# A change to a kernel

A Trainium2 kernel in raw Bass. Each change is traced through the code before it is run; then its result is given, and at the end why.

## The inputs

From the reference program:

~~~python
D_MODEL = 1024
BATCH = 1
SEQ = 256
DEPTH = 2
ROPE_THETA = 500000.0
NORM_EPS = 1e-6
LN_EPS = 1e-5
Q_BLOCK = 128
N_EVEN = (DEPTH + 1) // 2
N_ODD = DEPTH // 2
A_WIDTH = D_MODEL // 2
A_QK_DIM = 64
A_HEADS = A_WIDTH // (2 * A_QK_DIM)
A_V_DIM = 2 * A_QK_DIM
A_ROT = A_QK_DIM // 4
B_WIDTH = D_MODEL // 2
B_GROUPS = 4
B_GROUP_CH = B_WIDTH // B_GROUPS
B_CHUNK = 128
EVEN_IN = 3 * A_WIDTH + 2 * B_WIDTH
C_WIDTH = D_MODEL // 2
C_WINDOWS = (2, 4, 8, 16)
C_GROUPS = len(C_WINDOWS)
C_GROUP_CH = C_WIDTH // C_GROUPS
D_HEADS = 8
D_NOPE = 64
D_ROPE = 32
D_V = 64
D_Q_RANK = 384
D_KV_RANK = 256
D_WIDTH = D_HEADS * D_V
ODD_IN = C_WIDTH + D_Q_RANK + D_KV_RANK + D_ROPE
FFN_DENSE = 2816
N_EXPERTS = 8
TOP_K = 2
FFN_EXPERT = 3584
kernel_name = "hybrid_diffattn_sgu_pool_mla_moe"
~~~

The reference program's inputs, by name, type and shape:

~~~text
x: float32 [1, 256, 1024]
norm_mix_even: float32 [1, 1024]
w_in_even: float32 [1, 1024, 2560]
lam_q1: float32 [1, 64]
lam_k1: float32 [1, 64]
lam_q2: float32 [1, 64]
lam_k2: float32 [1, 64]
subln_g: float32 [1, 128]
sgu_ln_g: float32 [1, 512]
sgu_ln_b: float32 [1, 512]
sgu_w: float32 [1, 4, 128, 128]
sgu_b: float32 [1, 4, 128]
w_out_even: float32 [1, 1024, 1024]
norm_ffn_even: float32 [1, 1024]
ffn_wg: float32 [1, 1024, 2816]
ffn_wu: float32 [1, 1024, 2816]
ffn_wd: float32 [1, 2816, 1024]
norm_mix_odd: float32 [1, 1024]
w_in_odd: float32 [1, 1024, 1184]
pool_w: float32 [1, 4, 128, 128]
pool_scale: float32 [1, 512]
q_norm_g: float32 [1, 384]
w_uq: float32 [1, 384, 768]
kv_norm_g: float32 [1, 256]
w_ukv: float32 [1, 256, 1024]
w_out_odd: float32 [1, 1024, 1024]
norm_ffn_odd: float32 [1, 1024]
router: float32 [1, 1024, 8]
moe_wg: float32 [1, 8, 1024, 3584]
moe_wu: float32 [1, 8, 1024, 3584]
moe_wd: float32 [1, 8, 3584, 1024]
final_norm: float32 [1024]
~~~

## The kernel

This version passes the check below. Parts that the changes do not touch are left out, as marked.

~~~python
import math
from contextlib import ExitStack
import numpy as np
import concourse.bass as bass
from concourse import mybir
F32 = mybir.dt.float32
F32R = mybir.dt.float32r
I32 = mybir.dt.int32
ALU = mybir.AluOpType
ACT = mybir.ActivationFunctionType
AX = mybir.AxisListType
P = 128
D = 1024
S = 256
T = S // P
KC = D // P
NORM_EPS = 1e-6
LN_EPS = 1e-5
MAPS = 8
A_HEADS, A_QK, A_HALF = 4, 64, 8
D_QK, D_NOPE, D_HALF, D_V = 96, 64, 16, 64
A_SCALE = A_QK ** -0.5
D_SCALE = D_QK ** -0.5
# ... lines 24 to 40 left out
def constants():
# ... lines 42 to 60 left out
    bands = np.concatenate([band[:P], band[P:, :, P:]], axis=2)
    return table, np.ascontiguousarray(bands)
# ... lines 63 to 70 left out
def trunk(nc, A, consts_d, bands_d, out):
# ... lines 72 to 117 left out
    quanta = [(u, k) for u, unit in enumerate(units) for k in range(unit.quanta)]
    RING1, RING2, NQ = 4, 7, 4
    ORDER = []
    for f in range(FB):
        ORDER += [("gate", f), ("up", f)]
        if f:
            ORDER.append(("down", f - 1))
    ORDER.append(("down", FB - 1))
    UI = len(ORDER)
    QI = 4 * UI
    AHEAD = 2 * NQ
    assert UI % RING2 == 0 and QI % NQ == 0 and U1 % RING1 == 0
    pos_of = {o: n for n, o in enumerate(ORDER)}
# ... lines 131 to 137 stand in the diff
    for name, k in (("norm_mix_even", KC), ("norm_ffn_even", KC), ("norm_mix_odd", KC), ("norm_ffn_odd", KC),
                    ("q_norm_g", 3), ("kv_norm_g", 2), ("subln_g", 1)):
        GCOLS[name] = n
        n += k
    NG = n
    def first(name, i=0):
        return units[groups[name][i]].first
    def end(name, i=0):
        return units[groups[name][i]].first + units[groups[name][i]].quanta
    with ExitStack() as ctx:
        def sbuf(name, shape, dt=F32, on=ctx):
            return on.enter_context(nc.sbuf_tensor(name, [P] + list(shape), dt))
        def sem(name):
# ... lines 151 to 165 left out
        xt_hi = sbuf("xt_hi", [KC, S], F32R, on=turned)
        xt_lo = sbuf("xt_lo", [KC, S], F32R, on=turned)
# ... lines 168 to 181 left out
        qT = sbuf("qT", [MAPS, S], on=even)
        kT = sbuf("kT", [MAPS, S], on=even)
        e = sbuf("e", [MAPS, S], on=even)
        eT = sbuf("eT", [T, MAPS, P], on=even)
# ... lines 186 to 203 left out
        proj2 = sbuf("proj2", [T, 1184], on=odd)
        qT2 = sbuf("qT2", [MAPS, S], on=odd)
        kT2 = sbuf("kT2", [MAPS, S], on=odd)
        e2 = sbuf("e2", [MAPS, S], on=odd)
        eT2 = sbuf("eT2", [T, MAPS, P], on=odd)
        qf = sbuf("qf", [T, MAPS, D_QK], on=odd)
        kv = sbuf("kv", [T, MAPS, 2 * D_NOPE], on=odd)
        pool_w = sbuf("pool_w_sb", [4, P], on=odd)
        pool_s = sbuf("pool_s", [4], on=odd)
# ... lines 213 to 230 left out
        taken = [0]
        def small(*shape):
            a = taken[0]
            taken[0] += math.prod(shape)
            flat_part = xn[:, 1, a:taken[0]]
            if len(shape) == 2:
                return flat_part.rearrange("p (a b) -> p a b", a=shape[0])
            return flat_part.rearrange("p (a b c) -> p a b c", a=shape[0], b=shape[1])
        lg, top, rank, sel, gate, gtmp, place = (small(T, NE) for _ in range(7))
        cmp1, cmp2 = small(T, NE, NE), small(T, NE, NE)
        over, wts = small(4, NE), small(T, 4)
        rows, valid, more = small(T, ITEMS), small(T, ITEMS), small(T, 15)
        e_first = xn[:, 0, :].rearrange("p (m k) -> p m k", m=MAPS)
# ... lines 244 to 249 stand in the diff
        xs = nc.dram_tensor("xs", (ITEMS + 1, P, D), F32, kind="Internal").ap()
        def st(name, k=0, n=None):
            at, w = dict(SSQ=(0, 8), MS=(8, 8), ROOT=(16, 8), NEGMAX=(24, 8), ESUM=(32, 8), MAX=(40, 8), EINV=(48, 8),
                         SUM=(56, 2), NEGMU=(58, 2), VSQ=(60, 2), LDOT=(62, 2), LEXP=(64, 2), NLAM=(66, 1), TMP=(67, 1),
                         JUNK=(68, 1), MARK=(69, 1), LEFT=(70, 1), NEGMAX1=(72, 8), ESUM1=(80, 8),
                         EINV1=(88, 8), RSTD=(96, 2), LNBIAS=(98, 2), RSTDQK=(100, 4),
                         SUBC=(104, 1), TABLE=(105, 1))[name]
            return stats[:, at + k:at + k + (w if n is None else n)]
        def con(name):
            a, b = CONST[name]
            return table[:, a:b]
        ident = con("ident")
        def slot(s):
            return ring_a[:, s] if s < RING1 else ring_b[:, s - RING1]
        ident_in, const_in, x_in, lead_gain_in, grow_in, gain_in, even_in, bands_in, odd_in, rw_in = map(sem, (
            "ident_in", "const_in", "x_in", "lead_gain_in", "grow_in", "gain_in", "even_in", "bands_in", "odd_in", "rw_in"))
# ... lines 266 to 268 left out
        t_ready = [sem("t_ready0"), sem("t_ready1")]
        t_free = [sem("t_free0"), sem("t_free1")]
        t_head, evacuated, kv_first = map(sem, ("t_head", "evacuated", "kv_first"))
# ... lines 272 to 307 left out
        def filled(k):
            return t_ready[k % 2], k // 2 + 1
        def emptied(k):
            return t_free[k % 2], k // 2 + 1
        def fbank(k):
            return k % 2 if fills["mix_odd"] <= k < fills["mix_odd"] + 4 else 6 + k % 2
        EV = dict(q=1, k=2, vb=3, ub=4, v=5, cq=6, ckv=7, uq0=8, uq1=9, ukv0=10, ukv1=11, pool=12)
# ... lines 315 to 388 left out
        def _(pool):
            def gains(*parts):
                at = 0
                for v, w in parts:
                    pool.dma_start(gain[:, at:at + w], v.partition_broadcast(P)).then_inc(gain_in, 16)
                    at += w
# ... lines 395 to 401 left out
            pool.dma_start(rw[:, :, :], A["router"][0].rearrange("(c p) n -> p c n", p=P)).then_inc(rw_in, 16)
# ... lines 403 to 418 left out
            pool.dma_start(bands, bands_d).then_inc(bands_in, 16)
            pool.dma_start(pool_w[:, :, :], A["pool_w"][0].rearrange("g c d -> c g d")).then_inc(odd_in, 16)
            with nc.allow_non_contiguous_dma("512 words, once"):
                pool.dma_start(pool_s[:, :], A["pool_scale"][0].rearrange("(g d) -> d g", d=P)).then_inc(odd_in, 16)
# ... lines 423 to 450 left out
            def extras():
# ... lines 452 to 458 left out
                settle(g.tensor_tensor(one, over[:, 1, :].rearrange("p (u b) -> p u b", u=1).to_broadcast([P, EXTRA, NE]),
                                     nth, ALU.subtract))
# ... lines 461 to 472 left out
            def token_rows():
# ... lines 474 to 485 left out
                def larger(out_, x, y, n):
                    settle(g.tensor_tensor(d[:, :, 0:n], x, y, ALU.subtract))
# ... lines 488 to 499 left out
                settle(g.tensor_tensor(row_f[:, :, 0:1], row_f[:, :, 0:1], row_f[:, :, 1:2], ALU.subtract))
                g.tensor_scalar(row_of[:, :, :], row_f[:, :, :], -1.0, None, ALU.add).then_inc(rows_done, 1)
            def kept_gates():
                kept = NE - 1
                settle(g.memset(valid[:, :, kept:NE], 0.0))
                for n in range(2):
                    settle(g.tensor_tensor(valid[:, :, 0:kept], rows[:, :, 0:kept], row_f[:, :, n:n + 1].to_broadcast(
                        [P, T, kept]), ALU.subtract))
# ... lines 508 to 541 left out
        def _(act):
            split = [0]
            heads_made = [0]
            copy = nc.scalar.activation
# ... lines 546 to 550 left out
            def hi_upto(n):
                while split[0] < min(n, Q1):
                    q = split[0]
                    u, k = quanta[q]
                    w = units[u].quantum
                    if u == 0 and k < units[0].quanta - 1:
                        act.wait_ge(first_in[k], 16)
                    elif u == 0 or k == 0:
                        act.wait_ge(loaded[u % RING1], 16 * (u // RING1 + 1))
                    if q >= NQ:
                        act.wait_ge(q_used, q - NQ + 1)
                    copy(w_hi[:, q % NQ, 0:w], slot(u % RING1)[:, k * w:(k + 1) * w], ACT.Copy).then_inc(hi_done, 1)
                    split[0] += 1
            def norm_sums(srcs, junk):
                for c, src in enumerate(srcs):
                    copy(junk[c], src, ACT.Square, accum_out=st("SSQ", c, 1)).then_inc(ssq_done, 1)
            def half_sums(half, tiles=range(T), junk=xn):
                for t in tiles:
                    cols = slice(512 * half, 512 * half + 512)
                    copy(junk[:, t, cols], h[:, t, cols], ACT.Square,
                         accum_out=st("SSQ", 2 * half + t, 1)).then_inc(ssq_done, 1)
            def root(n, w, at=0):
                act.wait_ge(ms_done, n)
                copy(st("ROOT", at, w), st("MS", at, w), ACT.Sqrt).then_inc(root_done, 1)
            def head(name, f, dst, chunks=2, base=0, g=None, each=None):
# ... lines 576 to 579 left out
                if g is None:
                    ins = copy(dst[:, c0:c0 + chunks, :], src, ACT.Copy, scale=1.0 if each is None else each)
                else:
                    for c in range(chunks):
                        at = GCOLS[g] + 2 * f + c
                        ins = copy(dst[:, c0 + c, :], src[:, c, :], ACT.Copy, scale=gcol[:, at:at + 1])
                ins.then_inc(t_head, 1)
            def head_tile(name, t, each=1.0):
                k = fills[name] + t
                act.wait_ge(*filled(k))
                copy(xt_hi[:, 4:8, P * t:P * (t + 1)], ps[:, 6 + k % 2, :].rearrange("p (c s) -> p c s", c=4), ACT.Copy,
                     scale=each).then_inc(t_head, 1)
            def evac(k, dst, src):
                act.wait_ge(*filled(k))
                copy(dst, src, ACT.Copy).then_inc(t_free[k % 2], 1)
            def qk_even(name, f, to, w):
                k = fills[name] + f
                m = 2 * (f % 4)
                evac(k, to[0:w, m:m + 2, :], ps[0:w, 6 + k % 2, :].rearrange("p (m s) -> p m s", m=2))
            def exponentials(L, ee, qt, maps):
# ... lines 600 to 602 left out
                for m in maps:
                    ins = copy(mine[:, m, 0:w], mine[:, m, 0:w], ACT.Exp, bias=st(neg, m, 1), accum_out=st(total, m, 1))
                return ins
            act.wait_ge(ident_in, 16)
            copy(st("TABLE"), ident[:, 0:1], ACT.Copy)
            act.wait_ge(lead_gain_done, 1)
            for f in range(4):
                head("mix_even", f, xt_hi, g="norm_mix_even")
# ... lines 611 to 617 left out
            for t in range(T):
                ins = copy(proj[:, t, 0:512], ps[:, t, :], ACT.Copy, scale=st("RSTD", t, 1))
            ins.then_inc(evacuated, 1)
            hi_upto(end("k") + 2)
            k = fills["sgu_w"]
            evac(k, sgu_wT[:, :, :], ps[:, 6 + k % 2, :].rearrange("p (g q) -> p g q", g=4))
            hi_upto(end("k") + 3)
            act.wait_ge(q_used, end("k"))
            for t in range(T):
                ins = copy(proj[:, t, 512:1024], ps[:, 2 + t, :], ACT.Copy, scale=st("RSTD", t, 1))
            ins.then_inc(evacuated, 1)
# ... lines 629 to 634 left out
            for t in range(T):
                ins = copy(proj[:, t, 2048:2560], ps[:, t, :], ACT.Gelu_apprx_tanh, scale=st("RSTD", t, 1),
                           accum_out=st("SUM", t, 1))
            ins.then_inc(evacuated, 1)
            act.wait_ge(mu_done, 1)
            for t in range(T):
                copy(e[:, 2 * t:2 * t + 2, :], proj[:, t, 2048:2560].rearrange("p (a s) -> p a s", a=2),
# ... lines 642 to 646 left out
            copy(st("LEXP"), st("LDOT"), ACT.Exp).then_inc(lam_exp, 1)
# ... lines 648 to 652 left out
            for t in range(T):
                ins = copy(proj[:, t, 1536:2048], ps[:, 2 + t, :], ACT.Gelu_apprx_tanh, scale=st("RSTD", t, 1))
            ins.then_inc(evacuated, 1)
# ... lines 656 to 659 left out
            evac(k, eT[:, 0, 4:8, :], ps[:, 6 + k % 2, :].rearrange("p (m s) -> p m s", m=4))
# ... lines 661 to 667 left out
            for t in range(T):
                ins = copy(proj[:, t, 1024:1536], ps[:, t, :], ACT.Copy, scale=st("RSTD", t, 1))
            ins.then_inc(evacuated, 1)
# ... lines 671 to 673 left out
            evac(k, eT[:, 1, 0:4, :], ps[:, 6 + k % 2, :].rearrange("p (m s) -> p m s", m=4))
# ... lines 675 to 685 left out
            for f in range(2):
                head("ffn", f, xt_hi, g="norm_ffn_even")
# ... lines 688 to 691 left out
            for f in range(2, 4):
                head("ffn", f, xt_hi, g="norm_ffn_even")
            root(5, 2)
            for f, w in enumerate(widths):
# ... lines 696 to 700 left out
                copy(x, x, ACT.Silu).then_inc(fsilu, 1)
# ... lines 702 to 705 left out
                copy(f_hi[:, f % 2, 0:c, :], x, ACT.Copy).then_inc(f_head, 1)
# ... lines 707 to 709 left out
            for f in range(2):
                head("mix_odd", f, xt_hi, g="norm_mix_odd")
# ... lines 712 to 716 left out
            for f in range(2, 4):
                head("mix_odd", f, xt_hi, g="norm_mix_odd")
# ... lines 719 to 722 left out
            for t in range(T):
                ins = copy(proj2[:, t, 512:512 + CQ], ps[:, 2 + t, 0:CQ], ACT.Copy, scale=st("RSTD", t, 1))
            ins.then_inc(evacuated, 1)
            act.wait_ge(evacuated, EV["cq"])
            norm_sums([proj2[:, t, 512:512 + CQ] for t in range(T)], [qf_junk[:, t, 0:CQ] for t in range(T)])
# ... lines 728 to 732 left out
            for t in range(T):
                ins = copy(proj2[:, t, 896:1184], ps[:, 4 + t, 0:288], ACT.Copy, scale=st("RSTD", t, 1))
            ins.then_inc(evacuated, 1)
            act.wait_ge(evacuated, EV["ckv"])
            for t in range(T):
                copy(qf_junk[:, t, 0:CKV], proj2[:, t, 896:896 + CKV], ACT.Square,
# ... lines 739 to 746 left out
            for t in range(T):
                copy(qf[:, t, :, :].rearrange("p m d -> p (m d)"), flat[:, 1024 * t:1024 * t + 768], ACT.Copy,
                     scale=st("RSTDQK", t, 1)).then_inc(evacuated, 1)
            hi_upto(first("ukv") + 4)
            for t in range(T):
                act.wait_ge(*((kv_first, 1) if t == 0 else (q_used, end("ukv"))))
                src = flat[:, 2048 * (1 - t):2048 * (1 - t) + 1024].rearrange("p (m d) -> p m d", m=MAPS)
                copy(kf[:, t, :, 0:D_NOPE], src[:, :, 0:D_NOPE], ACT.Copy, scale=st("RSTDQK", 2 + t, 1))
                copy(kv[:, t, :, D_NOPE:2 * D_NOPE], src[:, :, D_NOPE:2 * D_NOPE], ACT.Copy,
                     scale=st("RSTDQK", 2 + t, 1)).then_inc(evacuated, 1)
            b = first("pool")
            hi_upto(b + 4)
            qk_even("qk_d", 0, qT2, D_QK)
            qk_even("qk_d", 2, qT2, D_QK)
            hi_upto(b + 5)
            act.wait_ge(xs_cleared, 16)
            qk_even("qk_d", 4, kT2, D_QK)
# ... lines 764 to 785 stand in the diff
            exponentials(1, e2, 1, range(4, 8)).then_inc(exped, 1)
            for f in range(0, 4, 2):
                k = fills["p1_d"] + f
                evac(k, eT2[:, f // 2, 4 * (f % 2):4 * (f % 2) + 4, :],
                     ps[:, 6 + k % 2, :].rearrange("p (m s) -> p m s", m=4))
            hi_upto(b + 7)
            head_tile("od", 0)
            hi_upto(b + 8)
            head_tile("od", 1)
            hi_upto(end("oo_att", 0) + 3)
            copy(st("TABLE"), ident[:, 0:1], ACT.Sqrt)
            act.wait_ge(h_done, 3)
            half_sums(0)
            hi_upto(Q1)
            evac(fills["router"], xT[:, 0:2, :], ps[:, 6 + fills["router"] % 2, :].rearrange("p (c s) -> p c s", c=2))
            act.wait_ge(h_done, 4)
            half_sums(1, (0,))
            k = fills["router"] + 2
            evac(k, xT[:, 4:6, :], ps[:, 6 + k % 2, :].rearrange("p (c s) -> p c s", c=2))
# ... lines 805 to 807 left out
            copy(wts[:, :, 1:2], wts[:, :, 0:1], ACT.Exp).then_inc(top_exp, 1)
            assert split[0] == Q1
            def expert_head(i, q):
# ... lines 811 to 815 left out
                nc.scalar.activation(w_hi[:, (Q1 + q) % NQ, 0:1024], slot(j % RING2)[:, 1024 * k:1024 * k + 1024],
                                     ACT.Copy).then_inc(hi_done, 1)
            def gathered_heads(n):
                act.wait_ge(gathered, 2 * (n + 1))
                nc.scalar.activation(xg_hi[:, :, :], ps[:, 0:2, :].rearrange("p b (c s) -> p (b c) s", s=P),
                                     ACT.Copy).then_inc(xg_head, 2)
            def first_heads(b):
                act.wait_ge(gathered, b + 1)
                nc.scalar.activation(xg_hi[:, 4 * b:4 * b + 4, :], ps[:, b, :].rearrange("p (c s) -> p c s", s=P),
                                     ACT.Copy).then_inc(xg_head, 1)
            def y_rows(i, half):
# ... lines 827 to 829 left out
                nc.scalar.activation(y_kept[:, 512 * half:512 * half + 512], ps[:, 4 + half, :],
                                     ACT.Copy).then_inc(y_out, 1)
            def y_heads(i):
                for n in range(PIECES):
# ... lines 834 to 837 left out
                    nc.scalar.activation(y_rows_out[:, piece_cols[n]], piece_of_y[n], ACT.Copy).then_inc(y_copied, 1)
            def item_heads(i, start, by_product):
# ... lines 840 to 846 left out
                def hT_heads(f):
                    act.wait_ge(hT_ready, FB * i + f + 1)
                    nc.scalar.activation(hT_hi[:, f % 2], ps[:, 7, :].rearrange("p (c s) -> p c s", c=4),
                                         ACT.Copy).then_inc(hT_head, 1)
                for f in range(FB):
# ... lines 852 to 854 left out
                    if by_product and f == 1:
                        act.wait_ge(pickT_ready, i - NE + 2)
                        nc.scalar.activation(pickT[:, :], ps[:, 6, 0:S], ACT.Copy).then_inc(pickT_done, 1)
# ... lines 858 to 877 left out
            copy(st("MARK"), ident[:, 0:1], ACT.Copy).then_inc(y_out, 1)
# ... lines 879 to 890 left out
            copy(st("TABLE"), ident[:, 0:1], ACT.Sqrt)
            y_heads(extra_count + NE - 1)
            for n in range(PIECES):
                for t in range(T):
                    act.wait_ge(last_added, T * n + t + 1)
                    copy(tokens[:, t, piece_cols[n]], h[:, t, piece_cols[n]], ACT.Square,
# ... lines 897 to 900 left out
            copy(xn[:, 1, :], xn[:, 1, :], ACT.Copy, scale=st("ROOT", 1, 1)).then_inc(out_ready1, 1)
        @block.vector
        def _(dve):
# ... lines 904 to 910 left out
            def lo_upto(n):
                while split[0] < min(n, Q1):
# ... lines 913 to 916 left out
                    v.tensor_tensor(w_lo[:, q % NQ, 0:w], slot(u % RING1)[:, k * w:(k + 1) * w],
                                    w_hi[:, q % NQ, 0:w].bitcast(F32), ALU.subtract).then_inc(lo_done, 1)
# ... lines 919 to 937 left out
            def rest(name, f, dst, chunks=2, base=0, g=None, each=None):
                k = fills[name] + f
                heads_seen[0] += 1
                dve.wait_ge(t_head, heads_seen[0])
                src = ps[:, fbank(k), 0:256 * chunks].rearrange("p (c s) -> p c s", c=chunks)
                hi, lo = (d[:, base + 2 * f:base + 2 * f + chunks, :] for d in dst)
                if g is not None:
                    for c in range(chunks):
                        at = GCOLS[g] + 2 * f + c
                        ins = v.scalar_tensor_tensor(out=lo[:, c, :], in0=src[:, c, :], scalar=gcol[:, at:at + 1],
                                                     in1=hi[:, c, :].bitcast(F32), op0=ALU.mult, op1=ALU.subtract)
                elif each is not None:
                    ins = v.scalar_tensor_tensor(out=lo, in0=src, scalar=each, in1=hi.bitcast(F32), op0=ALU.mult,
                                                 op1=ALU.subtract)
                else:
                    ins = v.tensor_tensor(lo, src, hi.bitcast(F32), ALU.subtract)
                ins.then_inc(t_free[k % 2], 1)
            def rest_tile(name, t, each=None):
                k = fills[name] + t
                heads_seen[0] += 1
                dve.wait_ge(t_head, heads_seen[0])
                src = ps[:, 6 + k % 2, :].rearrange("p (c s) -> p c s", c=4)
                hi, lo = (d[:, 4:8, P * t:P * (t + 1)] for d in (xt_hi, xt_lo))
                if each is None:
                    ins = v.tensor_tensor(lo, src, hi.bitcast(F32), ALU.subtract)
                else:
                    ins = v.scalar_tensor_tensor(out=lo, in0=src, scalar=each, in1=hi.bitcast(F32), op0=ALU.mult,
                                                 op1=ALU.subtract)
                ins.then_inc(t_free[k % 2], 1)
            def rope(x, tab, half, G, tmp):
# ... lines 968 to 975 left out
                v.tensor_tensor(x1, tmp[0], tmp[1], ALU.subtract)
# ... lines 977 to 981 left out
            def evac(k, dst, src):
                dve.wait_ge(*filled(k))
                v.tensor_copy(dst, src).then_inc(t_free[k % 2], 1)
            def qk_odd(name, f, to, w):
                k = fills[name] + f
                m = 2 * (f % 4)
                evac(k, to[0:w, m:m + 2, :], ps[0:w, 6 + k % 2, :].rearrange("p (m s) -> p m s", m=2))
            causal = con("causal").rearrange("p (u k) -> p u k", u=1).to_broadcast([P, MAPS, P])
            def scores0(L, scale, bank):
                dve.wait_ge(scored, 3 * L + 1)
                v.scalar_tensor_tensor(out=e_first, in0=ps[:, bank:bank + 2, :].rearrange("p b (m k) -> p (b m) k", k=P),
                                       scalar=scale, in1=causal, op0=ALU.mult, op1=ALU.add).then_inc(sc_read, 1)
# ... lines 994 to 996 left out
            def scores1(L, ee, scale, bank, half):
                dve.wait_ge(scored, 3 * L + 2 + half)
                sc = ps[:, bank:bank + 2, :].rearrange("p b (m k) -> p (b m) k", k=S)
                mine = ee[:, 4 * half:4 * half + 4, :]
                v.tensor_scalar(mine[:, :, 0:P], sc[:, :, 0:P], scale, None, ALU.mult)
                v.scalar_tensor_tensor(out=mine[:, :, P:S], in0=sc[:, :, P:S], scalar=scale, in1=causal[:, 0:4, :],
                                       op0=ALU.mult, op1=ALU.add).then_inc(sc_read, 1)
                dve.wait_ge(sc_read, 3 * L + 2 + half)
                ins = v.reduce_max(st("MAX", 4 * half, 4), mine, AX.X)
                if half:
                    link(ins)
                    v.tensor_scalar(st("NEGMAX1"), st("MAX"), -1.0, None, ALU.mult).then_inc(negmax, 1)
# ... lines 1009 to 1019 left out
            def wide(name, at, n, u):
                return st(name, at, n).rearrange("p (m u) -> p m u", u=1).to_broadcast([P, n, u])
            def residual(half, done, banks, scale=False):
                dve.wait_ge(q_used, done)
                for t in range(T):
                    hb = h[:, t, 512 * half:512 * half + 512]
                    src = ps[:, banks[t] + half * (banks[2]), :]
                    if scale:
# ... lines 1028 to 1031 left out
                ins.then_inc(down_added if scale else h_done, 1)
# ... lines 1033 to 1035 left out
            for f in range(4):
                rest("mix_even", f, (xt_hi, xt_lo), g="norm_mix_even")
# ... lines 1038 to 1042 left out
            at = GCOLS["subln_g"]
            v.tensor_scalar(st("SUBC"), gcol[:, at:at + 1], 1.0 - LAM_INIT, None, ALU.mult).then_inc(gains_done, 1)
# ... lines 1045 to 1047 left out
            for n in range(2):
                ins = v.tensor_tensor_reduce(out=lamj[:, n, :], in0=lamv[:, 2 * n, :], in1=lamv[:, 2 * n + 1, :], scale=1.0,
# ... lines 1050 to 1053 left out
            for b, name in enumerate(("q", "k")):
                lo_upto(end(name) + 4)
                dve.wait_ge(evacuated, EV[name])
# ... lines 1057 to 1063 left out
            dve.wait_ge(evacuated, EV["vb"])
# ... lines 1065 to 1073 left out
            scores1(0, e, A_SCALE, 4, 0)
            lo_upto(b + 6)
            scores1(0, e, A_SCALE, 4, 1)
            lo_upto(b + 7)
            dve.wait_ge(lam_exp, 1)
            link(v.tensor_tensor(st("NLAM"), st("LEXP", 1, 1), st("LEXP", 0, 1), ALU.subtract))
            link(v.tensor_scalar(st("NLAM"), st("NLAM"), LAM_INIT, None, ALU.subtract))
            combine(e_first, 0)
            lo_upto(end("ub") + 4)
            dve.wait_ge(evacuated, EV["ub"])
            for f in range(2):
                k = fills["mixed"] + f
                dve.wait_ge(*filled(k))
                for gr in range(4):
                    ub = proj[:, f, 1536 + P * gr:1536 + P * (gr + 1)]
                    ins = v.scalar_tensor_tensor(out=ub, in0=ps[:, 6 + k % 2, P * gr:P * (gr + 1)],
                                                 scalar=sgu_b[:, gr:gr + 1], in1=ub, op0=ALU.add, op1=ALU.mult)
                ins.then_inc(t_free[k % 2], 1)
# ... lines 1092 to 1099 left out
            evac(k, eT[:, 0, 0:4, :], ps[:, 6 + k % 2, :].rearrange("p (m s) -> p m s", m=4))
# ... lines 1101 to 1129 left out
            for f in range(2):
                rest("ffn", f, (xt_hi, xt_lo), g="norm_ffn_even")
            residual(1, end("oe_att", 1), (2, 0, 1))
            lo_upto(end("oe_att", 1) + 5)
            for f in range(2, 4):
                rest("ffn", f, (xt_hi, xt_lo), g="norm_ffn_even")
# ... lines 1136 to 1143 left out
            v.tensor_copy(rrow[:, :], ps[:, 6 + k % 2, 0:S]).then_inc(t_free[k % 2], 1)
            row = rrow[:, :].rearrange("p (u s) -> p u s", u=1)
            for f, w in enumerate(widths):
# ... lines 1147 to 1152 left out
                if f == 0:
                    dve.wait_ge(*emptied(fills["rrow"]))
# ... lines 1155 to 1161 left out
                v.tensor_tensor(f_lo[:, f % 2, 0:c, :], x, f_hi[:, f % 2, 0:c, :].bitcast(F32),
                                ALU.subtract).then_inc(f_done, 1)
            b = first("down", LAST)
            lo_upto(b + 4)
            residual(0, b + 1, (4, 6, 1), scale=True)
            for f in range(2):
                rest("mix_odd", f, (xt_hi, xt_lo), g="norm_mix_odd")
            lo_upto(b + 5)
            residual(1, b + 2, (4, 6, 1), scale=True)
            lo_upto(b + 7)
            for f in range(2, 4):
                rest("mix_odd", f, (xt_hi, xt_lo), g="norm_mix_odd")
# ... lines 1174 to 1184 left out
            kpe = proj2[:, :, 1152:1184].rearrange("p t (u k) -> p t u k", u=1)
            link(rope(kpe, "ropeD", D_HALF, 1, [e2[:, 4 + n, 0:T * D_HALF].rearrange("p (t u k) -> p t u k", t=T, u=1)
                                                for n in range(4)]))
            v.tensor_copy(kf[:, :, :, D_NOPE:D_QK], kpe.to_broadcast([P, T, MAPS, 2 * D_HALF])).then_inc(kpe_done, 1)
            inverse(4, "RSTDQK").then_inc(rstd_done, 1)
            lo_upto(first("uq") + 5)
            rest("ckv", 0, (c_hi, c_lo), base=3, g="kv_norm_g")
            lo_upto(first("ukv") + 4)
            dve.wait_ge(evacuated, EV["uq1"])
            rope(qf[:, :, :, D_NOPE:D_QK], "ropeD", D_HALF, MAPS, scratch(e2, MAPS, D_HALF)).then_inc(roped, 1)
            b = first("pool")
            lo_upto(b + 4)
            qk_odd("qk_d", 1, qT2, D_QK)
            qk_odd("qk_d", 3, qT2, D_QK)
            lo_upto(b + 5)
            dve.wait_ge(xs_cleared, 16)
            qk_odd("qk_d", 5, kT2, D_QK)
            lo_upto(b + 6)
            qk_odd("qk_d", 7, kT2, D_QK)
# ... lines 1204 to 1222 stand in the diff
                v.tensor_tensor(proj2[:, qt, 0:512].rearrange("p (m d) -> p m d", m=MAPS),
                                ps[:, qt, :].rearrange("p (m d) -> p m d", m=MAPS),
                                wide(("EINV", "EINV1")[qt], 0, MAPS, D_V), ALU.mult).then_inc(od_done, 1)
            lo_upto(b + 4)
            values_out(0)
            lo_upto(b + 5)
            dve.wait_ge(exped, 4)
            link(v.reciprocal(st("EINV1"), st("ESUM1")))
            for f in range(1, 4, 2):
                k = fills["p1_d"] + f
                evac(k, eT2[:, f // 2, 4 * (f % 2):4 * (f % 2) + 4, :],
                     ps[:, 6 + k % 2, :].rearrange("p (m s) -> p m s", m=4))
            lo_upto(b + 7)
            values_out(1)
            rest_tile("od", 0)
            lo_upto(b + 8)
            rest_tile("od", 1)
# ... lines 1240 to 1244 left out
            k = fills["router"] + 1
            evac(k, xT[:, 2:4, :], ps[:, 6 + k % 2, :].rearrange("p (c s) -> p c s", c=2))
            residual(1, end("oo_att", 1), (4, 2, 1))
            k = fills["router"] + 3
            evac(k, xT[:, 6:8, :], ps[:, 6 + k % 2, :].rearrange("p (c s) -> p c s", c=2))
# ... lines 1250 to 1262 left out
            link(v.tensor_tensor(wts[:, :, 0:1], top[:, :, 1:2], top[:, :, 0:1], ALU.subtract))
# ... lines 1264 to 1285 left out
            k = fills["prefix"]
# ... lines 1287 to 1297 left out
            def expert_rest(i, q):
                j, k = q // 4, q % 4
                dve.wait_ge(hi_done, Q1 + QI * i + q + 1)
                v.tensor_tensor(w_lo[:, (Q1 + q) % NQ, 0:1024], slot(j % RING2)[:, 1024 * k:1024 * k + 1024],
                                w_hi[:, (Q1 + q) % NQ, 0:1024].bitcast(F32), ALU.subtract).then_inc(lo_done, 1)
# ... lines 1303 to 1306 left out
            def gathered_rests(n):
                dve.wait_ge(xg_head, 2 * (n + 1))
                v.tensor_tensor(xg_lo[:, :, :], ps[:, 0:2, :].rearrange("p b (c s) -> p (b c) s", s=P),
                                xg_hi[:, :, :].bitcast(F32), ALU.subtract).then_inc(xg_rest, 2)
            def first_rests(b):
                dve.wait_ge(xg_head, b + 1)
                v.tensor_tensor(xg_lo[:, 4 * b:4 * b + 4, :], ps[:, b, :].rearrange("p (c s) -> p c s", s=P),
                                xg_hi[:, 4 * b:4 * b + 4, :].bitcast(F32), ALU.subtract).then_inc(xg_rest, 1)
# ... lines 1315 to 1330 left out
            def item_rests(i, start, by_product, kept=False):
# ... lines 1332 to 1338 left out
                def hT_rests(f):
                    dve.wait_ge(hT_head, FB * i + f + 1)
                    v.tensor_tensor(hT_lo[:, f % 2], ps[:, 7, :].rearrange("p (c s) -> p c s", c=4),
                                    hT_hi[:, f % 2].bitcast(F32), ALU.subtract).then_inc(hT_rest, 1)
# ... lines 1343 to 1397 left out
        def _(pe):
            def bank_free(k):
                if k >= 2:
                    pe.wait_ge(*emptied(k - 2))
# ... lines 1402 to 1405 left out
            def turn(name, f, src, chunks=2):
                k = fills[name] + f
                bank_free(k)
# ... lines 1409 to 1411 left out
                ins.then_inc(t_ready[k % 2], 1)
# ... lines 1413 to 1417 left out
            def turn_qk(name, f, w, src):
                k = fills[name] + f
                bank_free(k)
# ... lines 1421 to 1424 left out
                ins.then_inc(t_ready[k % 2], 1)
            def turn_probs(name, f, src):
                k = fills[name] + f
                bank_free(k)
                for m in range(4):
                    ins = pe.transpose(ps[:, 6 + k % 2, P * m:P * (m + 1)], src(m), ident)
                ins.then_inc(t_ready[k % 2], 1)
            def projection(q, kq, w, banks, tiles=range(T)):
                for t in tiles:
                    for c in range(2):
                        kc = 2 * kq + c
                        ins = three(ps[:, banks[t], 0:w], xt_hi[:, kc, P * t:P * (t + 1)], xt_lo[:, kc, P * t:P * (t + 1)],
                                    q % NQ, c * w, (c + 1) * w, kc == 0, kc == KC - 1)
                return ins
            def scores_first(qt_, kt_, w, bank):
                for m in range(MAPS):
# ... lines 1441 to 1454 left out
            def attention_tile(q, kq, half, banks, t):
                for c in range(2):
                    kc = 4 + 2 * kq + c
                    ins = three(ps[:, banks[t] + half, :], xt_hi[:, kc, P * t:P * (t + 1)],
                                xt_lo[:, kc, P * t:P * (t + 1)], q % NQ, 512 * c, 512 * c + 512, False, kc == KC - 1)
                return ins
            def attention_first(name, fill, banks):
                q = first(name, 0)
                pe.wait_ge(lo_done, q + 1)
                pe.wait_ge(*emptied(fill))
# ... lines 1465 to 1467 left out
                pe.wait_ge(*emptied(fill + 1))
# ... lines 1469 to 1475 left out
            def turn_tile(name, t, src):
                k = fills[name] + t
                bank_free(k)
                for c in range(4):
                    ins = pe.transpose(ps[:, 6 + k % 2, P * c:P * (c + 1)], src(c), ident)
                ins.then_inc(t_ready[k % 2], 1)
# ... lines 1482 to 1492 left out
            for kq in range(4):
                q = first("q") + kq
                pe.wait_ge(lo_done, q + 1)
                pe.wait_ge(*emptied(fills["mix_even"] + kq))
# ... lines 1497 to 1500 left out
            for kq in range(4):
# ... lines 1502 to 1504 left out
                if kq == 0:
                    k = fills["sgu_w"]
                    bank_free(k)
                    pe.wait_ge(sgu_masked, 1)
                    for gr in range(4):
                        ins = pe.transpose(ps[:, 6 + k % 2, P * gr:P * (gr + 1)], sgu_w[:, gr, :], ident)
                    ins.then_inc(t_ready[k % 2], 1)
            pe.wait_ge(evacuated, EV["q"])
# ... lines 1513 to 1523 left out
            pe.wait_ge(evacuated, EV["k"])
            for kq in range(4):
# ... lines 1526 to 1528 left out
                if kq == 0:
                    pe.wait_ge(*emptied(fills["qk_a"] + 6))
                    pe.wait_ge(*emptied(fills["qk_a"] + 7))
# ... lines 1532 to 1536 left out
                else:
                    pe.wait_ge(*emptied(fills["sgu_w"]))
                    pe.wait_ge(ln_applied, 2)
                    for f in range(2):
                        k = fills["mixed"] + f
                        bank_free(k)
                        for gr in range(4):
                            ins = pe.matmul(ps[:, 6 + k % 2, P * gr:P * (gr + 1)], sgu_wT[:, gr, :],
                                            proj[:, f, 2048 + P * gr:2048 + P * (gr + 1)], start=True, stop=True)
                        ins.then_inc(t_ready[k % 2], 1)
            pe.wait_ge(evacuated, EV["vb"])
            for kq in range(4):
# ... lines 1549 to 1554 left out
                elif kq == 2:
                    pe.wait_ge(*emptied(fills["mixed"] + 1))
                    pe.wait_ge(*emptied(fills["mixed"]))
# ... lines 1558 to 1560 left out
            pe.wait_ge(evacuated, EV["ub"])
            pe.wait_ge(*emptied(fills["ob"]))
            pe.wait_ge(*emptied(fills["ob"] + 1))
            for c in range(4):
                q = first("oe_mix") + c
                pe.wait_ge(lo_done, q + 1)
                if c == 0:
# ... lines 1568 to 1570 left out
                    pe.wait_ge(evacuated, EV["v"])
# ... lines 1572 to 1577 left out
                if c == 0:
                    pe.wait_ge(*emptied(fills["p0_a"]))
# ... lines 1580 to 1587 left out
                elif c == 1:
                    pe.wait_ge(*emptied(fills["p1_a"]))
                    pe.wait_ge(*emptied(fills["p1_a"] + 1))
# ... lines 1591 to 1606 left out
            def ffn_up(f, name):
# ... lines 1608 to 1610 left out
                for kq in range(unit.quanta):
# ... lines 1612 to 1614 left out
                    for n, fc in enumerate((0, 2, 1, 3) if opening else range(w // P)):
                        if opening and kq == 0 and n == 2:
                            pe.wait_ge(h_done, 2)
                        for c in range(per):
                            kc = kq * per + c
                            if opening and n == 0 and c % 2 == 0:
                                pe.wait_ge(*emptied(fills["ffn"] + kc // 2))
                            o = ps[:, base + fc, 256 * part:256 * part + 256]
                            a, b = c * w + P * fc, c * w + P * (fc + 1)
                            pe.matmul(o, w_hi[:, q % NQ, a:b], xt_hi[:, kc, :], start=(kc == 0), stop=False)
                            pe.matmul(o, w_hi[:, q % NQ, a:b], xt_lo[:, kc, :], start=False, stop=False)
                            ins = pe.matmul(o, w_lo[:, q % NQ, a:b], xt_hi[:, kc, :], start=False, stop=(kc == KC - 1))
# ... lines 1627 to 1630 left out
                    if opening and kq == 2:
                        k = fills["rrow"]
                        bank_free(k)
# ... lines 1634 to 1638 left out
                        ins.then_inc(t_ready[k % 2], 1)
# ... lines 1640 to 1658 left out
            for name, f in FORDER:
                if name == "gate" and f == 1:
                    pe.wait_ge(*emptied(fills["ffn"] + 3))
                    pe.wait_ge(*emptied(fills["rrow"]))
# ... lines 1663 to 1671 left out
            for name, w, banks in (("cq", CQ, (2, 3)), ("ckv", 1184 - CKV0, (4, 5))):
                for kq in range(4):
                    q = first(name) + kq
                    pe.wait_ge(lo_done, q + 1)
                    if name == "cq":
                        pe.wait_ge(*emptied(fills["mix_odd"] + kq))
# ... lines 1678 to 1682 left out
                    elif kq == 0:
                        pe.wait_ge(evacuated, EV["cq"])
                        turn("cq", 0, lambda c, t: proj2[:, t, 512 + P * c:512 + P * (c + 1)])
                        turn("cq", 1, lambda c, t: proj2[:, t, 512 + P * c:512 + P * (c + 1)], chunks=1)
            pe.wait_ge(*emptied(fills["mix_odd"] + 2))
            pe.wait_ge(*emptied(fills["mix_odd"] + 3))
            for c in range(3):
                q = first("uq") + c
                pe.wait_ge(lo_done, q + 1)
                if c == 0:
                    pe.wait_ge(*emptied(fills["cq"]))
                    pe.wait_ge(evacuated, EV["cq"])
                elif c == 2:
                    pe.wait_ge(*emptied(fills["cq"] + 1))
# ... lines 1697 to 1701 left out
                if c == 0:
                    pe.wait_ge(evacuated, EV["ckv"])
                    turn("ckv", 0, lambda c, t: proj2[:, t, 896 + P * c:896 + P * (c + 1)])
            pe.wait_ge(*emptied(fills["ckv"]))
            for t in range(T):
                pe.wait_ge(evacuated, EV["uq0"] if t else EV["ckv"])
# ... lines 1708 to 1721 left out
            pe.wait_ge(evacuated, EV["uq1"])
            for kq in range(4):
                q = first("pool") + kq
                pe.wait_ge(lo_done, q + 1)
                for t in range(T):
# ... lines 1727 to 1735 left out
                    elif (kq, t) == (1, 0):
                        turn_q(3)
                        pe.wait_ge(kpe_done, 1)
                        pe.wait_ge(evacuated, EV["ukv1"])
                        turn_k(4)
                    elif (kq, t) == (1, 1):
                        turn_k(5)
                        turn_k(6)
                    elif (kq, t) == (2, 0):
                        turn_k(7)
                    elif (kq, t) == (2, 1):
                        pe.wait_ge(*emptied(fills["qk_d"] + 6))
                        pe.wait_ge(*emptied(fills["qk_d"] + 7))
                        scores_first(qT2, kT2, D_QK, 0)
# ... lines 1750 to 1779 stand in the diff
            pe.wait_ge(evacuated, EV["ukv0"])
# ... lines 1781 to 1787 stand in the diff
                    for f in range(4):
                        turn_probs("p1_d", f, lambda m: e2[:, 4 * (f % 2) + m, P * (f // 2):P * (f // 2 + 1)])
                elif c == 2:
                    for f in range(4):
                        pe.wait_ge(*emptied(fills["p1_d"] + f))
                    for m in range(MAPS):
                        for kt in range(T):
                            ins = pe.matmul(ps[:, 1, D_V * m:D_V * (m + 1)], eT2[:, kt, m, :],
                                            kv[:, kt, m, D_NOPE:D_NOPE + D_V], start=(kt == 0), stop=(kt == T - 1))
                    ins.then_inc(o_ready, 1)
                    pe.wait_ge(od_done, 1)
                    turn_tile("od", 0, lambda c: proj2[:, 0, P * c:P * (c + 1)])
            pe.wait_ge(od_done, 2)
            turn_tile("od", 1, lambda c: proj2[:, 1, P * c:P * (c + 1)])
            attention_first("oo_att", fills["od"], odd_out)
            attention_second("oo_att", 0, odd_out)
            pe.wait_ge(h_done, 3)
            for f in range(2):
                turn("router", f, h_chunk)
# ... lines 1807 to 1814 left out
            pe.wait_ge(*emptied(fills["router"]))
            pe.wait_ge(*emptied(fills["router"] + 1))
            logits(0, 4)
            pe.wait_ge(h_done, 4)
            for f in range(2, 4):
                turn("router", f, h_chunk)
            keep_pace(2, 5, 256)
            pe.wait_ge(*emptied(fills["router"] + 2))
            pe.wait_ge(*emptied(fills["router"] + 3))
            logits(4, KC).then_inc(logits_done, 1)
            keep_pace(5, 5, 256)
            k = fills["prefix"]
# ... lines 1827 to 1833 left out
            pe.matmul(o[:, 2 * NE:3 * NE], ones, sel[:, 1, :], start=False, stop=True).then_inc(t_ready[k % 2], 1)
# ... lines 1835 to 1948 left out
INS = ["x", "norm_mix_even", "w_in_even", "lam_q1", "lam_k1", "lam_q2", "lam_k2", "subln_g", "sgu_ln_g", "sgu_ln_b",
       "sgu_w", "sgu_b", "w_out_even", "norm_ffn_even", "ffn_wg", "ffn_wu", "ffn_wd", "norm_mix_odd", "w_in_odd",
       "pool_w", "pool_scale", "q_norm_g", "w_uq", "kv_norm_g", "w_ukv", "w_out_odd", "norm_ffn_odd", "router",
       "moe_wg", "moe_wu", "moe_wd", "final_norm"]
def kernel(**inputs):
# ... lines 1954 to 1958 left out
    arrays["consts"], arrays["bands"] = constants()
# ... lines 1960 to 1962 left out
    trunk(nc, {n: aps[f"in_{n}"] for n in INS}, aps["consts"], aps["bands"], out)
    r = run(nc, [arrays], core_ids=[0])
    return r.results[0]["out_0"]
~~~

## The check

Each version is built for the chip and then run in the instruction-level simulator with its race detector on. The run must end, and the outputs must be finite and agree with the reference within bounds. A version can fail by a data race, a semaphore race, a deadlock, NaN or inf, wrong values, a read of memory that it has not written, or a refusal by the build. The simulator fills memory that was never written with NaN and refuses most reads of bytes that still belong to an earlier tile.

## Change 1, to the kernel above

~~~diff
--- before.py
+++ after.py
@@ -131,7 +131,7 @@
     fills, n = {}, 0
     for name, k in (("mix_even", 4), ("sgu_w", 1), ("qk_a", 8), ("mixed", 2), ("p0_a", 1), ("ob", 2),
                     ("p1_a", 2), ("oa", 2), ("ffn", 4), ("rrow", 1), ("mix_odd", 4), ("cq", 2), ("ckv", 1), ("qk_d", 8),
-                    ("pooled", 4), ("p0_d", 2), ("poolout", 4), ("p1_d", 4), ("od", 2), ("router", 4), ("prefix", 1)):
+                    ("p0_d", 2), ("pooled", 2), ("poolout", 2), ("p1_d", 4), ("od", 2), ("router", 4), ("prefix", 1)):
         fills[name] = n
         n += k
     GCOLS, n = {}, 0
@@ -244,6 +244,7 @@
         kf = xn[:, :, 0:768].rearrange("p t (m d) -> p t m d", m=MAPS)
         bands = eT2[:, :, :, :].rearrange("p t m q -> p (t m q)")[:, 0:4 * 384].rearrange("p (g s) -> p g s", g=4)
         pooledT = qf[:, :, :, :].rearrange("p t m d -> p (t m d)")[:, 0:4 * S].rearrange("p (g s) -> p g s", g=4)
+        probs_first = qT2[:, :, :].rearrange("p m s -> p (m s)")[:, 0:MAPS * P].rearrange("p (m q) -> p m q", m=MAPS)
         qf_junk = qf[:, :, :, :].rearrange("p t m d -> p t (m d)")
         ps = ctx.enter_context(nc.psum_tensor("ps", [P, 8, 512], F32))
         flat = ps[:, :, :].rearrange("p b n -> p (b n)")
@@ -764,22 +765,25 @@
             qk_even("qk_d", 6, kT2, D_QK)
             hi_upto(b + 7)
             exponentials(1, e2, 0, range(8)).then_inc(exped, 1)
-            hi_upto(b + 8)
             act.wait_ge(q_used, end("pool"))
             for t in range(T):
                 ins = copy(proj2[:, t, 0:512], ps[:, 2 + t, :], ACT.Copy, scale=st("RSTD", t, 1))
             ins.then_inc(evacuated, 1)
-            for f in range(4):
+            for f in range(2):
+                k = fills["p0_d"] + f
+                evac(k, probs_first[:, 4 * f:4 * f + 4, :], ps[:, 6 + k % 2, :].rearrange("p (m s) -> p m s", m=4))
+            hi_upto(b + 8)
+            for f in range(2):
                 k = fills["pooled"] + f
-                evac(k, pooledT[:, f, :], ps[:, 6 + k % 2, 0:256])
-            k = fills["p0_d"]
-            evac(k, eT2[:, 0, 0:4, :], ps[:, 6 + k % 2, :].rearrange("p (m s) -> p m s", m=4))
-            for f in range(4):
+                evac(k, pooledT[:, 2 * f:2 * f + 2, :], ps[:, 6 + k % 2, :].rearrange("p (g s) -> p g s", g=2))
+            act.wait_ge(odd_in, 32)
+            for f in range(2):
                 k = fills["poolout"] + f
                 act.wait_ge(*filled(k))
-                if f == 0:
-                    act.wait_ge(odd_in, 32)
-                copy(xt_hi[:, f, :], ps[:, 6 + k % 2, 0:256], ACT.Copy, scale=pool_s[:, f:f + 1]).then_inc(t_head, 1)
+                for n in range(2):
+                    gr = 2 * f + n
+                    ins = copy(xt_hi[:, gr, :], ps[:, 6 + k % 2, 256 * n:256 * (n + 1)], ACT.Copy, scale=pool_s[:, gr:gr + 1])
+                ins.then_inc(t_head, 1)
             exponentials(1, e2, 1, range(4))
             b = first("oo_mix")
             hi_upto(b + 5)
@@ -1204,19 +1208,20 @@
             lo_upto(b + 7)
             scores0(1, D_SCALE, 0)
             scores1(1, e2, D_SCALE, 0, 0)
+            scores1(1, e2, D_SCALE, 0, 1)
             lo_upto(b + 8)
-            scores1(1, e2, D_SCALE, 0, 1)
             dve.wait_ge(exped, 3)
             link(v.reciprocal(st("EINV"), st("ESUM")))
-            k = fills["p0_d"] + 1
-            evac(k, eT2[:, 0, 4:8, :], ps[:, 6 + k % 2, :].rearrange("p (m s) -> p m s", m=4))
-            for f in range(4):
+            for f in range(2):
                 k = fills["poolout"] + f
                 heads_seen[0] += 1
                 dve.wait_ge(t_head, heads_seen[0])
-                v.scalar_tensor_tensor(out=xt_lo[:, f, :], in0=ps[:, 6 + k % 2, 0:256], scalar=pool_s[:, f:f + 1],
-                                       in1=xt_hi[:, f, :].bitcast(F32), op0=ALU.mult,
-                                       op1=ALU.subtract).then_inc(t_free[k % 2], 1)
+                for n in range(2):
+                    gr = 2 * f + n
+                    ins = v.scalar_tensor_tensor(out=xt_lo[:, gr, :], in0=ps[:, 6 + k % 2, 256 * n:256 * (n + 1)],
+                                                 scalar=pool_s[:, gr:gr + 1], in1=xt_hi[:, gr, :].bitcast(F32), op0=ALU.mult,
+                                                 op1=ALU.subtract)
+                ins.then_inc(t_free[k % 2], 1)
             b = first("oo_mix")
             def values_out(qt):
                 dve.wait_ge(o_ready, 3 + qt)
@@ -1750,30 +1755,35 @@
                     else:
                         pe.wait_ge(sc_read, 4 + t)
                         scores_second(qT2, kT2, D_QK, 0, t)
-            pe.wait_ge(evacuated, EV["pool"])
-            pe.wait_ge(bands_in, 16)
-            for gr in range(4):
-                k = fills["pooled"] + gr
-                bank_free(k)
-                pe.matmul(ps[:, 6 + k % 2, 0:256], proj2[:, 0, P * gr:P * (gr + 1)], bands[:, gr, 0:256], start=True, stop=False)
-                ins = pe.matmul(ps[:, 6 + k % 2, P:256], proj2[:, 1, P * gr:P * (gr + 1)], bands[:, gr, 256:384], start=False,
-                                stop=True)
-                ins.then_inc(t_ready[k % 2], 1)
             pe.wait_ge(exped, 3)
             for f in range(2):
                 turn_probs("p0_d", f, lambda m: e_first[:, 4 * f + m, 0:P])
+            pe.wait_ge(evacuated, EV["pool"])
+            pe.wait_ge(bands_in, 16)
+            for f in range(2):
+                k = fills["pooled"] + f
+                bank_free(k)
+                for n in range(2):
+                    gr, at = 2 * f + n, 256 * n
+                    pe.matmul(ps[:, 6 + k % 2, at:at + 256], proj2[:, 0, P * gr:P * (gr + 1)], bands[:, gr, 0:256], start=True,
+                              stop=False)
+                    ins = pe.matmul(ps[:, 6 + k % 2, at + P:at + 256], proj2[:, 1, P * gr:P * (gr + 1)], bands[:, gr, 256:384],
+                                    start=False, stop=True)
+                ins.then_inc(t_ready[k % 2], 1)
             pe.wait_ge(odd_in, 32)
-            for gr in range(4):
-                k = fills["poolout"] + gr
-                bank_free(k)
-                pe.wait_ge(*emptied(fills["pooled"] + gr))
-                pe.matmul(ps[:, 6 + k % 2, 0:256], pool_w[:, gr, :], pooledT[:, gr, :], start=True, stop=True).then_inc(
-                    t_ready[k % 2], 1)
+            for f in range(2):
+                k = fills["poolout"] + f
+                pe.wait_ge(*emptied(fills["pooled"] + f))
+                for n in range(2):
+                    gr = 2 * f + n
+                    ins = pe.matmul(ps[:, 6 + k % 2, 256 * n:256 * (n + 1)], pool_w[:, gr, :], pooledT[:, gr, :], start=True,
+                                    stop=True)
+                ins.then_inc(t_ready[k % 2], 1)
             pe.wait_ge(*emptied(fills["p0_d"]))
             pe.wait_ge(*emptied(fills["p0_d"] + 1))
             pe.wait_ge(sc_read, 6)
             for m in range(MAPS):
-                ins = pe.matmul(ps[:, 0, D_V * m:D_V * (m + 1)], eT2[:, 0, m, :], kv[:, 0, m, D_NOPE:D_NOPE + D_V], start=True,
+                ins = pe.matmul(ps[:, 0, D_V * m:D_V * (m + 1)], probs_first[:, m, :], kv[:, 0, m, D_NOPE:D_NOPE + D_V], start=True,
                                 stop=True)
             ins.then_inc(o_ready, 1)
             odd_out = (4, 2)
@@ -1781,7 +1791,8 @@
             for c in range(4):
                 q = first("oo_mix") + c
                 pe.wait_ge(lo_done, q + 1)
-                pe.wait_ge(*emptied(fills["poolout"] + c))
+                if c % 2 == 0:
+                    pe.wait_ge(*emptied(fills["poolout"] + c // 2))
                 mix_rows(q, c, xt_hi, xt_lo, odd_out, c == 0)
                 if c == 1:
                     pe.wait_ge(exped, 4)
~~~

### Trace

1. Hunks in order.
   - `fills`: `pooled` 4, `p0_d` 2, `poolout` 4 become `p0_d` 2, `pooled` 2, `poolout` 2.
   - `probs_first`: a new view of the first 1024 words per partition of `qT2`.
   - ACT: `hi_upto(b + 8)` moves behind the p0_d evacuations. Both p0_d fills are now evacuated by ACT into `probs_first`. pooled and poolout run as two fills of two groups, and the `odd_in` wait moves up.
   - DVE: the second `scores1` moves before `lo_upto(b + 8)`, the p0_d evacuation goes away, and poolout has two trips.
   - PE: the p0_d transposes move before pooled, poolout loses `bank_free`, and the first values matmul reads `probs_first`.
   - PE `oo_mix` waits on `poolout + c // 2` at even c.

2. Fill numbers. The names before add up to mix_even 0, sgu_w 4, qk_a 5, mixed 13, p0_a 15, ob 16, p1_a 18, oa 20, ffn 22, rrow 26, mix_odd 27, cq 31, ckv 33, qk_d 34. So p0_d is 42 and 43, pooled 44 and 45, poolout 46 and 47, p1_d 48 to 51, od 52 and 53, router 54 to 57, prefix 58. Formerly p1_d began at 52, od at 56, router at 58, prefix at 62. Each shift is four, so banks 6 and 7 keep their parity. Each fill before the last must give one `t_ready` and one `t_free`.

3. Increments. PE raises `t_ready` once per fill in all three blocks, after the inner loop. For `t_free`, ACT `evac` gives 42 to 45 one each, and DVE gives 46 and 47 one each through `ins.then_inc`. `filled(42)` is `t_ready[0] >= 22` and `filled(47)` is `t_ready[1] >= 24`, both matching one per fill. No count is short.

4. Does the missing `bank_free` in poolout leave bank 6 unguarded? For k = 46 it would be `emptied(44)`. The line `pe.wait_ge(*emptied(fills["pooled"] + f))` with f = 0 is `emptied(44)`, and with f = 1 it is `emptied(45)`. The wait is the same. pooled waits on 42 and 43, p0_d on 40 and 41 (qk_d 6 by ACT, 7 by DVE), p1_d on 46 and 47. Since each fill in a bank waits for the one before it, increments of `t_free` from ACT and DVE cannot swap, and no wait can be met by the wrong one.

5. Two groups in one bank. For f = 0 the first matmul writes columns 0:256 with `start=True`, and the second adds at 128:256 where the bits are set. Then n = 1 starts at 256:512, which by the Trainium skill's PSUM page clears the written-bits of the whole bank but not the data. Group 0 has finished by then, so nothing is lost. Its own second matmul adds at 384:512, whose bits the preceding matmul has just set. In poolout all matmuls are single. The sequence for f = 1 is the same in bank 7, with groups 2 and 3.

6. Does `probs_first` overwrite a live `qT2`? ACT waits `filled(42)`, raised by transposes that PE issues after the whole pool loop, so after `scores_second(qT2, kT2, D_QK, 0, t)` for t = 0 and 1. The tensor engine page states that matmuls start and complete in program order, so the transposes' increment implies the score reads are over. Earlier DVE writes of `qT2` were read by those scores, so they too are behind.

7. Are all bytes of `probs_first` written before being read? f = 0 writes maps 0 to 3 and f = 1 maps 4 to 7, on 128 partitions, which covers 1024 words; the rows 96 to 127 that qk_d never wrote are covered too. PE waits `emptied(42)` and `emptied(43)` before the values matmul. Shapes are [128, 128] stationary against [128, 64] moving, fp32.

8. `qT2` now lives longer, until the values matmul. Later tensors over that memory are in left-out lines, so their waits cannot be traced in full here. This stays a residual risk without a printed fault.

9. Bands. They cover words 0 to 1535 of `eT2`. Formerly p0_d wrote `eT2[:, 0]` after pooled; now p0_d comes first but writes elsewhere. The next writers of `eT2` are p1_d evacuations, which wait on transposes issued behind the pooled matmuls. At c == 2 the values for tile 1 read only what p1_d wrote, all 16 maps by f = 0 to 3: f // 2 picks the tile and f % 2 the half.

10. `pooledT` lies over `qf`. Its former readers, the `turn_q` transposes, precede pooled on PE, and ACT writes after `filled(44)`. Two groups per fill give [128, 2, 256] from 512 words, as the rearrange says. PE reads group 2f + n after `emptied(44 + f)`.

11. Does moving `hi_upto(b + 8)` make a cycle? Quantum b+7 waits `q_used` b+4, which `act.wait_ge(q_used, end("pool"))` has already met. Before it, ACT needs the p0_d transposes, which need `exped` 3, raised earlier on ACT, and the fills 40 and 41, already freed. PE reaches them after `sc_read` 5, which DVE gives before its new `scores1` half 1; that half needs only `scored` 6 from the (3, 1) trip. DVE then waits at `lo_upto(b + 8)` for ACT, which depends on nothing DVE does later. No cycle.

12. Next, PE waits `evacuated` pool: ACT raises it before p0_d evacuation, in its own order. pooled needs 42 and 43 freed, which ACT does before `hi_upto`. poolout needs ACT's pooled evacuations; `sc_read` 6 is given by the moved `scores1`. All run forward.

13. `t_head`: ACT now raises it twice for poolout and DVE adds two to `heads_seen`, so later `rest_tile` counts agree. The increment sits on the second of two copies; the PSUM page calls the ScalarE queue strict FIFO, and an increment on the engine's instruction fires at its completion. DVE reads bank 6 while ACT moves on to bank 7, so the two never read one bank together. DVE takes one PSUM input, one SBUF input and a `[P, 1]` scalar, which is legal. `act.wait_ge(odd_in, 32)` still precedes the use of `pool_s`.

14. `oo_mix`: c = 0 waits `emptied(46)`, which covers groups 0 and 1 and so c = 1; c = 2 waits `emptied(47)`, covering groups 2 and 3. DVE's increment follows its wait on `t_head`, so `xt_hi` is covered as well. The projection's reads of `xt_hi` lie before on PE.

15. Scores banks. The values matmul writes bank 0 after `sc_read` 6, so DVE's last score read is over. ACT reads banks 2 and 3 after `q_used` end of pool, and PE writes bank 2 again in `oo_mix` only behind `evacuated` pool. `values_out(0)` overwrites `proj2` after `o_ready` 3, which follows the pooled reads. `e_first` is transposed after `exped` 3, and its removed DVE evacuation took no other wait with it: DVE still waits `exped` 3 for `ESUM`.

16. Weighing. No count, bank, order or shape in the printed lines fails. The riskiest new access is ACT writing `probs_first` over `qT2`, closed by `act.wait_ge(*filled(k))` inside `evac` behind the score matmuls; its longer life against left-out later tensors is the remaining doubt, and it would show as a data race. The forecast is a pass.

Verdict before the run: it passes the check (chance of passing: 82 in 100).

### Result

The version passed the check.

## Why change 1 passed

A near version failed with a data race:

~~~text
RaceCondition: Single-core race (core 0)
READ(eT2) without proper synchronization with prior op WRITE(eT2) which is Activation instruction #250, but this READ is only synchronized with Activation instructions through #249.
Prior Instruction I-1278 : ACT Activation wait:S[t_ready1]>=22 out=[dt.float32@eT2_set+512:[[2048, 128], [1, 512]]] in=[dt.float32@ps_set+3584:[[4096, 128], [1, 512]], 0, 1, 0] func=ActivationFunctionType.Copy  update:S[t_free1]++1
[cut]
~~~

From that version to this one:

~~~diff
--- before.py
+++ after.py
@@ -245,4 +245,5 @@
         bands = eT2[:, :, :, :].rearrange("p t m q -> p (t m q)")[:, 0:4 * 384].rearrange("p (g s) -> p g s", g=4)
         pooledT = qf[:, :, :, :].rearrange("p t m d -> p (t m d)")[:, 0:4 * S].rearrange("p (g s) -> p g s", g=4)
+        probs_first = qT2[:, :, :].rearrange("p m s -> p (m s)")[:, 0:MAPS * P].rearrange("p (m q) -> p m q", m=MAPS)
         qf_junk = qf[:, :, :, :].rearrange("p t m d -> p t (m d)")
         ps = ctx.enter_context(nc.psum_tensor("ps", [P, 8, 512], F32))
@@ -771,5 +772,5 @@
             for f in range(2):
                 k = fills["p0_d"] + f
-                evac(k, eT2[:, 0, 4 * f:4 * f + 4, :], ps[:, 6 + k % 2, :].rearrange("p (m s) -> p m s", m=4))
+                evac(k, probs_first[:, 4 * f:4 * f + 4, :], ps[:, 6 + k % 2, :].rearrange("p (m s) -> p m s", m=4))
             hi_upto(b + 8)
             for f in range(2):
@@ -1783,5 +1784,5 @@
             pe.wait_ge(sc_read, 6)
             for m in range(MAPS):
-                ins = pe.matmul(ps[:, 0, D_V * m:D_V * (m + 1)], eT2[:, 0, m, :], kv[:, 0, m, D_NOPE:D_NOPE + D_V], start=True,
+                ins = pe.matmul(ps[:, 0, D_V * m:D_V * (m + 1)], probs_first[:, m, :], kv[:, 0, m, D_NOPE:D_NOPE + D_V], start=True,
                                 stop=True)
             ins.then_inc(o_ready, 1)
~~~

The risky place is the band table. `bands` is a view of the first 4·384 = 1536 words of `eT2`. PE now issues the p0_d transposes before the pooled matmuls, so their evacuation runs while the bands are still needed.

The line that keeps this right is `evac(k, probs_first[:, 4 * f:4 * f + 4, :], ...)`, which writes to `qT2`. ACT waits `filled(42)`, raised behind the last score matmuls, so `qT2` is dead by then. The values matmul reads the same view.

The near version wrote `eT2[:, 0, 4 * f:4 * f + 4, :]`. The message names the f = 1 write: words 512 to 1023, from PSUM word 3584 = 7·512, with `t_ready1 >= 22`, which is fill 43. The reader is not named; likely it is the pooled matmul of group 1, reading `bands` words 384 to 639. PE had waited only `emptied(42)`, likely ACT #249.

The f = 0 write was ordered, but it had already replaced words 0 to 511. A further wait would therefore have left wrong values (not run).

The rule comes from the code (two views of one buffer) and from the message. In the kernel before the change, the pooled matmuls came ahead of the p0_d transposes on PE, so they had finished reading.

On a chip. No chip run of this version is shown, and a pass in the simulator leaves that open.

The trace in hindsight. The forecast was right. Step 9 decided it: bands in words 0 to 1535, p0_d now first but written elsewhere, next writers of `eT2` behind the pooled matmuls. Step 6 closed the new target.

Recounted: fills 42 to 58, `filled(42)` = 22, `filled(47)` = 24, `scored` 6, `sc_read` 5 and 6, `q_used` b+4.

Step 8 left the longer life of `qT2` open because the later tensors over that memory are in left-out lines; the run settles it for the simulator. Step 10's `turn_q` readers of `qf` also rested on left-out lines. Step 16 ranked `qT2` as riskiest; the near version broke at the bands of step 9.

To carry over. When a block that writes a buffer is moved ahead of a block that reads another view over the same buffer, list all views with their word ranges and check that the last read by any of them comes before the moved write.
